# A change to a kernel

A Trainium2 kernel in Tile. Each change is traced through the code before it is run; then its result is given, and at the end why.

## The inputs

From the reference program:

~~~python
D_MODEL = 1024
BATCH = 1
SEQ = 2048
DEPTH = 1
CHUNK = 64
RWKV_HEADS = 16
RWKV_HEAD_DIM = 64
RWKV_WIDTH = RWKV_HEADS * RWKV_HEAD_DIM
DECAY_LORA = 64
ICLR_LORA = 64
S5_GROUPS = 32
S5_GROUP_DIM = 16
S5_WIDTH = S5_GROUPS * S5_GROUP_DIM
S5_STATE = 64
SHIFT_WIDTH = 3 * RWKV_WIDTH + DECAY_LORA + ICLR_LORA
IN_WIDTH = SHIFT_WIDTH + RWKV_WIDTH + 2 * S5_WIDTH + 2 * D_MODEL
SPLIT_POINTS = (SHIFT_WIDTH,
                SHIFT_WIDTH + RWKV_WIDTH,
                SHIFT_WIDTH + RWKV_WIDTH + S5_WIDTH,
                SHIFT_WIDTH + RWKV_WIDTH + 2 * S5_WIDTH,
                SHIFT_WIDTH + RWKV_WIDTH + 2 * S5_WIDTH + D_MODEL)
RWKV_SPLITS = (RWKV_WIDTH, 2 * RWKV_WIDTH, 3 * RWKV_WIDTH, 3 * RWKV_WIDTH + DECAY_LORA)
RMS_EPS = 1e-6
LNX_EPS = 64e-5
DT_MIN = 1e-3
DT_MAX = 1e-1
kernel_name = 'rwkv7_s5_gated_hybrid_block'
_first_inputs = setup_inputs
_narrow_inputs = setup_inputs
~~~

The reference program's inputs, by name, type and shape:

~~~text
x: float32 [1, 2048, 1024]
norm_g: float32 [1, 1024]
w_in: float32 [1, 1024, 7296]
mu_shift: float32 [1, 3200]
w0: float32 [1, 1024]
w_up: float32 [1, 64, 1024]
a0: float32 [1, 1024]
a_up: float32 [1, 64, 1024]
k_k: float32 [1, 1024]
k_a: float32 [1, 1024]
r_k: float32 [1, 16, 64]
lnx_g: float32 [1, 1024]
lnx_b: float32 [1, 1024]
lam_re: float32 [1, 32, 64]
lam_im: float32 [1, 32, 64]
log_dt: float32 [1, 32]
b_re: float32 [1, 32, 64, 16]
b_im: float32 [1, 32, 64, 16]
c_re: float32 [1, 32, 16, 64]
c_im: float32 [1, 32, 16, 64]
d_skip: float32 [1, 32, 16]
w_glu: float32 [1, 512, 1024]
b_glu: float32 [1, 1024]
p_a: float32 [1, 1024, 1024]
p_b: float32 [1, 512, 1024]
w_out: float32 [1, 1024, 1024]
final_g: float32 [1024]
~~~

## The kernel

This version passes the check below. Parts that the changes do not touch are left out, as marked.

~~~python
import math
from contextlib import ExitStack
import concourse.bass as bass
import concourse.tile as tile
from concourse import mybir
from concourse._compat import with_exitstack
from concourse.masks import make_identity
F32 = mybir.dt.float32
F32R = mybir.dt.float32r
AF = mybir.ActivationFunctionType
ALU = mybir.AluOpType
PSUM = bass.MemoryType.PSUM
DRAM = bass.MemoryType.DRAM
P = 128
T = 2048
D = 1024
NP = 8
TB = 512
NTB = T // TB
C = 64
NC = TB // C
G = 32
GB = 8
SC = 8
# ... lines 25 to 33 stand in the diff
@with_exitstack
def tile_rwkv7_s5_block(
    ctx: ExitStack,
    tc: tile.TileContext,
    x: bass.AP,
    norm_g: bass.AP,
    w_in: bass.AP,
# ... lines 41 to 65 left out
):
    nc = tc.nc
    pe, dve, act, pool, sp = nc.tensor, nc.vector, nc.scalar, nc.gpsimd, nc.sync
# ... lines 69 to 72 left out
    wp = ctx.enter_context(tc.tile_pool(name="wp", bufs=2))
    psg = ctx.enter_context(tc.tile_pool(name="psg", bufs=2, space=PSUM))
    psm = ctx.enter_context(tc.tile_pool(name="psm", bufs=3, space=PSUM))
# ... lines 76 to 87 left out
    def ctile(name, shape, dt=F32):
        return const.tile(shape, dt, tag=name, name=name)
# ... lines 90 to 92 left out
    ones = wp.tile([P, 4, P], F32, tag="raw", name="ones")[:, 0, :]
# ... lines 94 to 97 left out
    amask = ctile("amask", [P, 2, C])
# ... lines 99 to 109 left out
    mhalf = ctile("mhalf", [P, 1])
# ... lines 111 to 113 left out
    prows = wp.tile([P, 4, P], F32, tag="raw", name="prows")[0:93, 0, :]
    o = 0
    for src, n in ((mu_shift, 25), (w0, 8), (a0, 8), (k_k, 8), (k_a, 8), (r_k, 8), (lnx_g, 8), (lnx_b, 8), (d_skip, 4), (b_glu, 8)):
# ... lines 117 to 119 left out
        sp.dma_start(out=prows[o:o + n, :], in_=s.rearrange("(n p) -> n p", p=P))
        o += n
    pps = psm.tile([P, 512], F32, tag="m", name="pps")
    pe.transpose(pps[:, 0:93], prows, ident[0:93, 0:93])
    prm = ctile("prm", [P, 93])
    dve.tensor_copy(prm, pps[:, 0:93])
    pd = ctile("pd", [P, 25 + 8 * 4 + 8])
    dve.tensor_scalar(out=pd[:, 0:25], in0=prm[:, 0:25], scalar1=-1.0, scalar2=1.0, op0=ALU.mult, op1=ALU.add)
# ... lines 128 to 133 stand in the diff
    def omm(i):
        return pd[:, i:i + 1]
# ... lines 136 to 151 stand in the diff
            hi, lo = w[k // 4]
            pe.matmul(ps, hi[:, k % 4, :], xhi[:, k, :], start=(k == 0), stop=False)
            pe.matmul(ps, hi[:, k % 4, :], xlo[:, k, :], start=False, stop=False)
            pe.matmul(ps, lo[:, k % 4, :], xhi[:, k, :], start=False, stop=(k == nk - 1))
            if k % n == n - 1:
                yield 3 * n
    def gemm(ps, w, xs, nk):
        for _ in gemm_g(ps, w, xs, nk):
            pass
    def split(hi, lo, src, scale=None):
        if scale is None:
            act.copy(hi, src)
            dve.tensor_tensor(out=lo, in0=src, in1=hi.bitcast(F32), op=ALU.subtract)
        else:
            act.activation(out=hi, in_=src, func=AF.Copy, scale=scale)
            dve.scalar_tensor_tensor(out=lo, in0=src, scalar=scale, in1=hi.bitcast(F32), op0=ALU.mult, op1=ALU.subtract)
    with ExitStack() as ph1:
        one = ph1.enter_context(tc.tile_pool(name="one", bufs=1))
        up = ph1.enter_context(tc.tile_pool(name="up", bufs=2))
        u1 = ph1.enter_context(tc.tile_pool(name="u1", bufs=1))
        zp = ph1.enter_context(tc.tile_pool(name="zp", bufs=3))
        sm = ph1.enter_context(tc.tile_pool(name="sm", bufs=3))
        hp = ph1.enter_context(tc.tile_pool(name="hp", bufs=2))
        pst = ph1.enter_context(tc.tile_pool(name="pst", bufs=2, space=PSUM))
        pso = ph1.enter_context(tc.tile_pool(name="pso", bufs=1, space=PSUM))
        drx = ph1.enter_context(tc.tile_pool(name="drx", bufs=2, space=DRAM))
        carry = one.tile([P, 25], F32, tag="carry", name="carry")
        pool.memset(carry, 0.0)
# ... lines 180 to 210 stand in the diff
                    act.activation(out=junk, in_=xf, func=AF.Square, accum_out=ss[:, q:q + 1])
                dve.tensor_tensor(out=ss[:, 0:1], in0=ss[:, 0:1], in1=ss[:, 1:2], op=ALU.add)
                dve.tensor_scalar(out=ss[:, 0:1], in0=ss[:, 0:1], scalar1=1.0 / D, scalar2=1e-6, op0=ALU.mult, op1=ALU.add)
# ... lines 214 to 241 stand in the diff
                        for k in range(4):
                            kk_ = 4 * a + k
                            pe.matmul(ps, hi[:, k, :], xhi[:, kk_, :], start=(kk_ == 0), stop=False)
                            pe.matmul(ps, hi[:, k, :], xlo[:, kk_, :], start=False, stop=False)
                            pe.matmul(ps, lo[:, k, :], xhi[:, kk_, :], start=False, stop=(kk_ == 7))
# ... lines 247 to 261 stand in the diff
                shift(ps, zl, 24)
                act.activation(out=zl[0:64], in_=zl[0:64], func=AF.Tanh)
                XW[tb] = hp.tile([P, TB], F32R, tag="xw", name=f"xw{tb}")
                XA[tb] = hp.tile([P, TB], F32R, tag="xa", name=f"xa{tb}")
                act.copy(XW[tb][0:64], zl[0:64])
                act.copy(XA[tb][64:128], zl[64:128])
                dve.tensor_tensor(out=XW[tb][64:128], in0=zl[0:64], in1=XW[tb][0:64].bitcast(F32), op=ALU.subtract)
                dve.tensor_tensor(out=XA[tb][0:64], in0=zl[64:128], in1=XA[tb][64:128].bitcast(F32), op=ALU.subtract)
            return [Job(w_in[:, 3072:3200], tbs, f"lora{tbs[0]}", fin)]
        def rkv(p, tbs):
            jobs = []
            for i, key in enumerate(("r", "k", "v")):
                def fin(tb, ps, i=i, key=key):
                    dst = zp.tile([P, TB], F32, tag=key, name=f"z{key}{tb}_{p}")
                    shift(ps, dst, i * 8 + p)
                    Z[p, tb, key] = dst
                jobs.append(Job(w_in[:, i * D + p * P:i * D + (p + 1) * P], tbs, f"{key}{p}{tbs[0]}", fin))
            return jobs
        base = {"u": 4224, "ga": 3200, "gb": 4736, "ma": 5248, "mb": 6272}
        def extra(kind, i, tbs):
            c0 = base[kind] + i * P
            def fin(tb, ps):
                nm = f"{kind}{i}_{tb}"
                t = u1.tile([P, TB], F32, tag="sq", bufs=2, name="ex" + nm)
                if kind == "gb" or kind == "ga":
                    act.activation(out=t, in_=ps, func=AF.Tanh, scale=0.5)
                    dve.scalar_tensor_tensor(out=t, in0=t, scalar=1.0, in1=ps, op0=ALU.add, op1=ALU.mult)
                    pool.dma_start(out=(gb_d if kind == "gb" else ga_d)[tb][i * P:(i + 1) * P, :], in_=t)
                elif kind == "u":
                    act.copy(t.rearrange("p (s c) -> p c s", s=SC), ps.rearrange("p (c s) -> p c s", s=SC))
                    pool.dma_start(out=us_d[i][:, :, tb * 64:(tb + 1) * 64], in_=t.rearrange("p (s c) -> p s c", s=SC))
                else:
                    act.activation(out=t, in_=ps, func=AF.Tanh, scale=0.5)
                    dst = sa_d if kind == "ma" else sb_d
                    pool.dma_start(out=dst[tb][i * P:(i + 1) * P, :], in_=t)
            return Job(w_in[:, c0:c0 + P], tbs, f"{kind}{i}{tbs[0]}", fin)
        LW = {}
        def lora_w(p, half):
            n = f"_{p}_{half}"
            lraw = wp.tile([P, 2, P], F32, tag="lraw", bufs=1, name="lraw" + n)
            for i, src in enumerate((w_up, a_up)):
                for j in range(2):
                    sp.dma_start(out=lraw[64 * j:64 * j + 64, i, :], in_=src[0, :, p * P:(p + 1) * P])
            lhi = wp.tile([P, 2, P], F32R, tag="lhi", bufs=1, name="lhi" + n)
            llo = wp.tile([P, P], F32R, tag="llo", bufs=1, name="llo" + n)
            act.copy(lhi, lraw)
            for j in range(2):
                dve.tensor_tensor(out=llo[HS[j]], in0=lraw[HS[j], j, :], in1=lhi[HS[j], j, :].bitcast(F32), op=ALU.subtract)
            LW[p, half] = (lhi, llo)
        def prep1(p, tb):
            n = f"_{p}_{tb}"
            r, k, v = Z[p, tb, "r"], Z[p, tb, "k"], Z.pop((p, tb, "v"))
            xw, xa = XW[tb], XA[tb]
            u = U[p, tb] = dict(v=v)
            lhi, llo = LW[p, tb // 2]
            psi = psm.tile([P, TB], F32, tag="m", name="psi" + n)
            pe.matmul(psi, lhi[:, 1, :], xa, start=True, stop=False)
# ... lines 319 to 362 stand in the diff
            u = U[p, tb]
            po = u["po"]
            y = u1.tile([P, TB], F32, tag="y", name="y" + n)
            act.copy(y, po)
            u["y"] = y
        def post1b(p, tb):
            n = f"_{p}_{tb}"
            u = U[p, tb]
            sq = u1.tile([P, TB], F32, tag="ysq", name="ysq" + n)
            act.activation(out=sq, in_=u["y"], func=AF.Square)
# ... lines 373 to 418 stand in the diff
            y = u["y"]
            dve.scalar_tensor_tensor(out=y, in0=y, scalar=col(65, p), in1=u["rs"], op0=ALU.mult, op1=ALU.mult)
# ... lines 421 to 431 stand in the diff
                pas = [psm.tile([P, 4, 2 * C], F32, tag="m", name=f"A{n}_{c2}_{h}") for h in range(2)]
                for i in range(4):
                    c = 4 * c2 + i
                    for h in range(2):
# ... lines 436 to 442 stand in the diff
                            s0 = 64 * h + 32 * b
                            sp.dma_start(out=ld[h, b].rearrange("c s t -> s c t"), in_=at[s0:s0 + 32, :, h, 32 * b:32 * b + 32])
                yield
            ix = u1.tile([P, 32, 32], F32, tag="IX", name="IX" + n)
            ldf = ld.rearrange("h b c s t -> (h b c) s t")
            for q in range(4):
                sp.dma_start(out=ix[32 * q:32 * q + 32], in_=ldf)
            bt = up.tile([P, NC, 2, C], F32, tag="BT", name="BT" + n)
# ... lines 451 to 456 left out
            su = up.tile([P, NC, P], F32, tag="SU", name="SU" + n)
            u.update(su=su, at=at, bt=bt)
            pv = psm.tile([P, NC, C], F32, tag="m", name="pv" + n)
            for c in range(NC):
                for h in range(2):
                    pe.matmul(pv[HS[1 - h], c, :], v[HS[h], c * C:(c + 1) * C], cen[HS[h], HS[h]], start=True, stop=True)
            act.copy(su[64:128, :, 0:64], pv[64:128])
            act.copy(su[0:64, :, 64:128], pv[0:64])
# ... lines 465 to 483 stand in the diff
            for q in range(4):
                sp.dma_start(out=rdf[:, :, q, :], in_=rf[32 * q:32 * q + 32])
            r64 = up.tile([P, NC, C], F32, tag="R64", name="R64" + n)
            for h in range(2):
                for b in range(2):
                    s0 = 64 * h + 32 * b
                    sp.dma_start(out=r64[s0:s0 + 32, :, 32 * b:32 * b + 32], in_=rd[h, b].rearrange("c a q t -> (a q) c t"))
                pool.memset(r64[64 * h + 32:64 * h + 64, :, 0:32], 0.0)
# ... lines 492 to 501 stand in the diff
                    s0 = 64 * h
                    pe.matmul(pz[s0 + 32:s0 + 64, 32 * c:32 * c + 32], at[s0:s0 + 32, c, h, 32:64], t11[s0:s0 + 32, c, :], start=True, stop=True)
# ... lines 504 to 509 stand in the diff
            for c in range(NC):
                for h in range(2):
                    s0 = 64 * h
                    pe.matmul(pr[s0:s0 + 32, 32 * c:32 * c + 32], zt[s0 + 32:s0 + 64, c, :], r64[s0 + 32:s0 + 64, c, 32:64], start=True, stop=True)
            for h in range(2):
                s0 = 64 * h
                act.copy(r64[s0:s0 + 32, :, 32:64], pr[s0:s0 + 32, 0:256].rearrange("p (c t) -> p c t", t=32))
            yield
# ... lines 518 to 524 stand in the diff
                cur = su[:, c, :]
# ... lines 526 to 545 stand in the diff
                    pe.matmul(pn[HS[h], 0:C], bt[:, c, h, :], cur[:, HS[h]], start=True, stop=True)
                for h in range(2):
                    if c + 1 < NC:
                        nxt = su[HS[h], c + 1, HS[h]]
                    elif tb % 2 == 0:
                        nxt = U[p, tb + 1]["su"][HS[h], 0, HS[h]]
                    else:
                        nxt = ust[HS[h], p, :]
                    dve.scalar_tensor_tensor(out=nxt, in0=pn[HS[h], 0:C], scalar=dec[HS[h]], in1=us[HS[h]], op0=ALU.mult, op1=ALU.add)
                for h in range(2):
                    pe.matmul(oc[HS[h]], cur[:, HS[h]], at[:, c, h, C:2 * C], start=False, stop=True)
                yield
        units = [(p, tb) for half in range(2) for p in range(NP) for tb in (2 * half, 2 * half + 1)]
        NU = len(units)
        def drain(g):
            for _ in g:
                pass
        exs = [("u", i) for i in range(4)] + [("ga", 0), ("gb", 0), ("ga", 1), ("gb", 1), ("gb", 2), ("gb", 3)]
        rest = [("ma", i) for i in range(8)] + [("mb", i) for i in range(8)]
        for q in range(2, 8):
            exs += [("ga", q)] + rest[:2]
            rest = rest[2:]
        exs += rest
        h0, h1 = (0, 1), (2, 3)
        jobs = []
        it = iter(exs)
        def take(n, tbs):
            return [extra(*next(it), tbs) for _ in range(n)]
        pro = lora(h0) + rkv(0, h0)
        pro2 = take(6, h0) + rkv(1, h0)
        for q, ne in zip(range(2, 8), (3, 4, 4, 4, 4, 3)):
# ... lines 577 to 657 stand in the diff
        sw = ph2.enter_context(tc.tile_pool(name="s5w", bufs=1))
        s2 = ph2.enter_context(tc.tile_pool(name="s5x", bufs=2))
        ya = ph2.enter_context(tc.tile_pool(name="ya", bufs=1))
        psx = ph2.enter_context(tc.tile_pool(name="psx", bufs=1, space=PSUM))
        psy = ph2.enter_context(tc.tile_pool(name="psy", bufs=2, space=PSUM))
        drs = ph2.enter_context(tc.tile_pool(name="drs", bufs=1, space=DRAM))
        def tt(o_, a, b, op, e=None):
            (e or dve).tensor_tensor(out=o_, in0=a, in1=b, op=op)
        MU, AD, SU = ALU.mult, ALU.add, ALU.subtract
        def st(name, shape=None):
            return one.tile(shape or [P, G], F32, tag=name, name=name)
# ... lines 669 to 677 left out
        sp.dma_start(out=dt, in_=log_dt[0].partition_broadcast(P))
# ... lines 679 to 727 left out
        for _ in range(2):
            tt(rho, rho, rho, MU)
        er, ei = st("er"), st("ei")
        for _ in range(3):
# ... lines 732 to 750 left out
        for i, s in enumerate((c_re, c_im)):
            cr = s2.tile([P, 4, C], F32, tag="cload", name=f"cl{i}")
            sp.dma_start(out=cr, in_=s[0].rearrange("(a g) h p -> (g h) a p", a=4))
            for a in range(4):
                ps = psm.tile([P, 512], F32, tag="m", name=f"cps{i}_{a}")
                pe.transpose(ps[0:64, 0:P], cr[:, a, :], ident)
                src = ps[0:64, 0:P].rearrange("p (g h) -> p g h", h=16)
# ... lines 758 to 878 left out
        def stage_a(tb):
            hi = ya.tile([P, 8, TB], F32R, tag="yhi", name=f"yhi{tb}")
            lo = ya.tile([P, 8, TB], F32R, tag="ylo", name=f"ylo{tb}")
            for q in range(4):
                raw = s2.tile([P, 8, P], F32, tag="yraw", name=f"yraw{tb}_{q}")
# ... lines 884 to 886 left out
            for m in range(8):
# ... lines 888 to 890 left out
                sg = s2.tile([P, TB], F32, tag="sg", name=f"sg{m}_{tb}")
# ... lines 892 to 897 left out
    with ExitStack() as ph3:
        wo = ph3.enter_context(tc.tile_pool(name="wo", bufs=1))
        e2 = ph3.enter_context(tc.tile_pool(name="e2", bufs=2))
        e1 = ph3.enter_context(tc.tile_pool(name="e1", bufs=1))
        pso = ph3.enter_context(tc.tile_pool(name="psout", bufs=1, space=PSUM))
        fgb = wo.tile([P, D], F32, tag="fgb", name="fgb")
        sp.dma_start(out=fgb, in_=final_g.partition_broadcast(P))
        whi = wo.tile([P, 8, D], F32R, tag="wohi", name="wohi")
        wlo = wo.tile([P, 8, D], F32R, tag="wolo", name="wolo")
        for k in range(8):
            raw = e2.tile([P, 8, P], F32, tag="xres", name=f"woraw{k}")
# ... lines 909 to 911 left out
        for tb in range(NTB):
            hi = e1.tile([P, 4, TB], F32R, tag="yshi", name=f"yshi{tb}")
            lo = e1.tile([P, 4, TB], F32R, tag="yslo", name=f"yslo{tb}")
            for k in range(4):
                raw = e2.tile([P, TB], F32, tag="sgb", name=f"ysraw{tb}_{k}")
# ... lines 917 to 971 left out
def kernel(**inputs):
# ... lines 973 to 979 left out
    for name in _INS:
        a = _np.ascontiguousarray(inputs[name])
        arrays[f"in_{name}_dram"] = a
        args.append(nc.dram_tensor(f"in_{name}_dram", a.shape, _mybir.dt.from_np(a.dtype), kind="ExternalInput").ap())
    for i, (shape, dtype) in enumerate(_OUTS):
        dt = _mybir.dt.from_np(_np.dtype(dtype))
        args.append(nc.dram_tensor(f"out_{i}_dram", shape, dt, kind="ExternalOutput").ap())
# ... lines 987 to 991 left out
~~~

## The check

Each version is built for the chip and then run in the instruction-level simulator with its race detector on. The run must end, and the outputs must be finite and agree with the reference within bounds. A version can fail by a data race, a semaphore race, a deadlock, NaN or inf, wrong values, a read of memory that it has not written, or a refusal by the build. The simulator fills memory that was never written with NaN and refuses most reads of bytes that still belong to an earlier tile. Tile gives a tile its slot at its first write; tiles of one tag take their slots in the order in which the code first writes them, while other ready work may be reordered; a deadlock over slots is found when the kernel is built.

## Change 1, to the kernel above

~~~diff
--- before.py
+++ after.py
@@ -25,9 +25,9 @@
 NCH = T // SC
 EH = math.exp(-0.5)
 MAGIC = 12582912.0
-MANUAL = {mybir.EngineType.PE}
 RATE = 6.75
-SKIP = (6, 7, 15, 16, 17)
+SKIP = ()
+SOLVE = 4
 C1 = 6.28125
 C2 = 0.0019350051879882812
 C3 = 2.0 * math.pi - C1 - C2
@@ -128,6 +128,9 @@
     dve.tensor_scalar(out=pd[:, 25:41], in0=prm[:, 25:41], scalar1=0.5, scalar2=None, op0=ALU.mult)
     dve.tensor_scalar(out=pd[:, 41:49], in0=prm[:, 49:57], scalar1=0.5, scalar2=None, op0=ALU.mult)
     dve.tensor_scalar(out=pd[:, 49:57], in0=prm[:, 49:57], scalar1=-0.5, scalar2=1.0, op0=ALU.mult, op1=ALU.add)
+    pd2 = ctile("pd2", [P, 57])
+    dve.tensor_scalar(out=pd2[:, 41:49], in0=prm[:, 41:49], scalar1=0.5, scalar2=None, op0=ALU.mult)
+    dve.tensor_scalar(out=pd2[:, 49:57], in0=prm[:, 41:49], scalar1=-1.0, scalar2=None, op0=ALU.mult)
     dve.tensor_scalar(out=pd[:, 57:65], in0=prm[:, 85:93], scalar1=0.5, scalar2=None, op0=ALU.mult)
     def mu(i):
         return prm[:, i:i + 1]
@@ -136,16 +139,20 @@
     def col(base, i, tl=None):
         tl = prm if tl is None else tl
         return tl[:, base + i:base + i + 1]
-    def load_w(src, nk, name):
-        parts = []
+    def dma_w(src, nk, name):
+        raws = []
         for a in range(0, nk, 4):
             raw = wp.tile([P, 4, P], F32, tag="raw", name=f"raw_{name}_{a}")
             pool.dma_start(out=raw, in_=src[a * P:(a + 4) * P, :].rearrange("(k p) c -> p k c", p=P))
-            hi = wp.tile([P, 4, P], F32R, tag="whi", bufs=3, name=f"whi_{name}_{a}")
-            lo = wp.tile([P, 4, P], F32R, tag="wlo", bufs=3, name=f"wlo_{name}_{a}")
-            split(hi, lo, raw)
-            parts.append((hi, lo))
-        return parts
+            raws.append(raw)
+        return raws
+    def split_w(raw, name):
+        hi = wp.tile([P, 4, P], F32R, tag="whi", bufs=3, name=f"whi_{name}")
+        lo = wp.tile([P, 4, P], F32R, tag="wlo", bufs=3, name=f"wlo_{name}")
+        split(hi, lo, raw)
+        return hi, lo
+    def load_w(src, nk, name):
+        return [split_w(raw, f"{name}_{i}") for i, raw in enumerate(dma_w(src, nk, name))]
     def gemm_g(ps, w, xs, nk, n=2):
         xhi, xlo = xs
         for k in range(nk):
@@ -180,31 +187,30 @@
         ust = one.tile([P, NP, C], F32, tag="ust", name="ust")
         pool.memset(ust, 0.0)
         HS = (slice(0, 64), slice(64, 128))
-        selr = one.tile([P, 4, 32], F32, tag="selr", name="selr")
+        selr = one.tile([P, 32], F32, tag="selr", name="selr")
         pool.memset(selr, 0.0)
-        for q in range(3):
-            for h in range(2):
-                pool.memset(selr[HS[h], q, 2 * q + h:2 * q + h + 1], 1.0)
-        scv = one.tile([P, 2], F32, tag="scv", name="scv")
-        pool.memset(scv[0:64, 0:1], 1.0)
-        pool.memset(scv[64:128, 0:1], 1.0 / 64)
-        pool.memset(scv[0:64, 1:2], 0.0)
-        pool.memset(scv[64:128, 1:2], 64e-5)
+        for h in range(2):
+            pool.memset(selr[HS[h], h:h + 1], 1.0)
+        onec = one.tile([P, 1], F32, tag="onec", name="onec")
+        pool.memset(onec, 1.0)
         def c3(t):
             return t.rearrange("p (c t) -> p c t", t=C)
         H, XW, XA, Z, GT, U = {}, {}, {}, {}, {}, {}
         ngb = one.tile([P, D], F32, tag="ngb", name="ngb")
         sp.dma_start(out=ngb, in_=norm_g[0].partition_broadcast(P))
-        def phase_a(tb):
+        def phase_a(tb, early):
             hhi = hp.tile([P, 8, TB], F32R, tag="hhi", name=f"hhi{tb}")
             hlo = hp.tile([P, 8, TB], F32R, tag="hlo", name=f"hlo{tb}")
             H[tb] = (hhi, hlo)
-            for j in range(TB // P):
+            def front(j):
                 t0 = tb * TB + j * P
                 ss = sm.tile([P, 2], F32, tag="ss", name=f"ss_{tb}_{j}")
                 xs = []
                 for q in range(2):
-                    xf = wp.tile([P, 4, P], F32, tag="raw", name=f"x_{tb}_{j}_{q}").rearrange("p k c -> p (k c)")
+                    if early:
+                        xf = zp.tile([P, TB], F32, tag="rk"[q], name=f"x_{tb}_{j}_{q}")
+                    else:
+                        xf = u1.tile([P, TB], F32, tag="sq", bufs=2, name=f"x_{tb}_{j}_{q}")
                     sp.dma_start(out=xf, in_=x[t0:t0 + P, 512 * q:512 * q + 512])
                     xs.append(xf)
                     junk = psm.tile([P, 512], F32, tag="m", name=f"junk_{tb}_{j}_{q}")
@@ -214,28 +220,50 @@
                 pool.tensor_tensor(out=ss[:, 0:1], in0=ss[:, 0:1], in1=mhalf, op=ALU.pow)
                 for q in range(2):
                     dve.scalar_tensor_tensor(out=xs[q], in0=xs[q], scalar=ss[:, 0:1], in1=ngb[:, 512 * q:512 * q + 512], op0=ALU.mult, op1=ALU.mult)
-                yield
+                return xs
+            def back(j, xs):
                 for q in range(2):
                     ps = psm.tile([P, 4, P], F32, tag="m", name=f"tps_{tb}_{j}_{q}")
                     for i in range(4):
                         pe.transpose(ps[:, i, :], xs[q][:, i * P:(i + 1) * P], ident)
                     split(hhi[:, 4 * q:4 * q + 4, j * P:(j + 1) * P], hlo[:, 4 * q:4 * q + 4, j * P:(j + 1) * P], ps)
+            nx = front(0)
+            yield
+            for j in range(TB // P):
+                more = j + 1 < TB // P
+                if early:
+                    cur, nx = nx, front(j + 1) if more else None
+                    back(j, cur)
+                else:
+                    back(j, nx)
+                    yield
+                    nx = front(j + 1) if more else None
                 yield
         def shift(ps, dst, ci):
             act.activation(out=dst, in_=ps, func=AF.Copy, scale=omm(ci))
             dve.scalar_tensor_tensor(out=dst[:, 1:TB], in0=ps[:, 0:TB - 1], scalar=mu(ci), in1=dst[:, 1:TB], op0=ALU.mult, op1=ALU.add)
             dve.scalar_tensor_tensor(out=dst[:, 0:1], in0=carry[:, ci:ci + 1], scalar=mu(ci), in1=dst[:, 0:1], op0=ALU.mult, op1=ALU.add)
             act.copy(carry[:, ci:ci + 1], ps[:, TB - 1:TB])
+        late = []
+        def flush():
+            while late:
+                late.pop(0)()
         class Job:
             def __init__(self, src, tbs, name, fin):
-                self.src, self.tbs, self.name, self.fin, self.w = src, tbs, name, fin, None
-            def load(self):
-                if self.w is None:
-                    self.w = load_w(self.src, 8, self.name)
+                self.src, self.tbs, self.name, self.fin = src, tbs, name, fin
+                self.raws, self.w = None, []
+            def dma(self):
+                if self.raws is None:
+                    self.raws = dma_w(self.src, 8, self.name)
+            def split(self, i):
+                self.dma()
+                while len(self.w) <= i:
+                    self.w.append(split_w(self.raws[len(self.w)], f"{self.name}_{len(self.w)}"))
             def run(self):
-                self.load()
                 pss = [psg.tile([P, TB], F32, tag="g", name=f"p{self.name}_{tb}") for tb in self.tbs]
-                for a, (hi, lo) in enumerate(self.w):
+                for a in range(2):
+                    self.split(a)
+                    hi, lo = self.w[a]
                     for i, tb in enumerate(self.tbs):
                         xhi, xlo = H[tb]
                         ps = pss[i]
@@ -247,15 +275,41 @@
                             if k == 1:
                                 yield
                         if a == 1:
-                            self.fin(tb, ps)
+                            late.append(lambda tb=tb, ps=ps: self.fin(tb, ps))
                         yield
         class Free:
             def __init__(self, gen):
                 self.gen = gen
-            def load(self):
+            def dma(self):
+                pass
+            def split(self, i):
                 pass
             def run(self):
                 yield from self.gen
+        def stream(js):
+            none = Free(())
+            js = list(js) + [none, none]
+            js[0].split(1)
+            js[1].dma()
+            for i, j in enumerate(js[:-2]):
+                nxt, nx2 = js[i + 1], js[i + 2]
+                if isinstance(j, Free):
+                    nxt.split(1)
+                    for _ in j.run():
+                        flush()
+                        yield
+                    nx2.dma()
+                    continue
+                ny = 4 * len(j.tbs)
+                for y, _ in enumerate(j.run()):
+                    if y == ny // 4:
+                        nxt.split(0)
+                    if y == ny - 2:
+                        nxt.split(1)
+                        nx2.dma()
+                    flush()
+                    yield
+            flush()
         def lora(tbs):
             def fin(tb, ps):
                 zl = u1.tile([P, TB], F32, tag="sq", bufs=2, name=f"zl{tb}")
@@ -319,44 +373,48 @@
             pe.matmul(psi, llo[64:128, :], xa[64:128, :], start=False, stop=True)
             th = u1.tile([P, TB], F32, tag="tha", name="tha" + n)
             act.activation(out=th, in_=psi, func=AF.Tanh, bias=col(33, p, pd), scale=0.5)
-            sq = u1.tile([P, TB], F32, tag="sq", bufs=2, name="sq" + n)
-            act.activation(out=sq, in_=k, func=AF.Square, scale=col(41, p))
-            u["sq"] = sq
             psw = psm.tile([P, TB], F32, tag="m", name="psw" + n)
             pe.matmul(psw, lhi[:, 0, :], xw, start=True, stop=False)
             pe.matmul(psw, llo[0:64, :], xw[0:64, :], start=False, stop=True)
             g = u1.tile([P, TB], F32, tag="G", name="G" + n)
             act.activation(out=g, in_=psw, func=AF.Tanh, bias=col(25, p, pd), scale=0.5)
-            dve.tensor_scalar(out=g, in0=g, scalar1=-EH / 2, scalar2=-EH / 2, op0=ALU.mult, op1=ALU.add)
+            act.activation(out=g, in_=g, func=AF.Copy, bias=-EH / 2, scale=-EH / 2)
+            sq = u1.tile([P, TB], F32, tag="sq", bufs=2, name="sq" + n)
+            act.activation(out=sq, in_=k, func=AF.Square, scale=col(41, p))
+            yield
+            kh = u1.tile([P, TB], F32, tag="kh", name="kh" + n)
+            act.activation(out=kh, in_=th, func=AF.Identity, bias=col(49, p, pd), scale=col(41, p, pd))
             dve.tensor_tensor_scan(out=g, data0=smask.rearrange("p c t -> p (c t)"), data1=g, initial=0.0, op0=ALU.mult, op1=ALU.add)
+            dve.scalar_tensor_tensor(out=th, in0=th, scalar=1.0, in1=k, op0=ALU.add, op1=ALU.mult)
             eg = u1.tile([P, TB], F32, tag="eG", name="eG" + n)
             act.activation(out=eg, in_=g, func=AF.Exp)
-            dec = sm.tile([P, NC, 1], F32, tag="dec", name="dec" + n)
-            dve.tensor_copy(dec, c3(eg)[:, :, C - 1:C])
             en = g
             act.activation(out=en, in_=g, func=AF.Exp, scale=-1.0)
-            kh = u1.tile([P, TB], F32, tag="kh", name="kh" + n)
-            dve.tensor_scalar(out=kh, in0=th, scalar1=col(41, p, pd), scalar2=col(49, p, pd), op0=ALU.mult, op1=ALU.add)
+            yield
+            pss = psm.tile([P, TB], F32, tag="m", name="pss" + n)
+            for c in range(NC):
+                for h in range(2):
+                    pe.matmul(pss[HS[h], c:c + 1], sq[HS[h], c * C:(c + 1) * C], onec[HS[h], :], start=True, stop=True)
             dve.tensor_tensor(out=kh, in0=k, in1=kh, op=ALU.mult)
+            dd = sm.tile([P, NC], F32, tag="dd", name="dd" + n)
+            dve.tensor_scalar(out=dd, in0=pss[:, 0:NC], scalar1=1e-24, scalar2=None, op0=ALU.max)
+            dve.reciprocal(dd, dd)
+            yield
             bk = u1.tile([P, NC, 3, C], F32, tag="BK", name="BK" + n)
             dve.tensor_tensor(out=bk[:, :, 1, :], in0=c3(kh), in1=c3(en), op=ALU.mult)
             dve.scalar_tensor_tensor(out=kh, in0=r, scalar=col(57, p), in1=kh, op0=ALU.mult, op1=ALU.mult)
-            u["rk"] = kh
-            u["dec"] = dec
-            yield
-            ar = up.tile([P, NC, 2 * C], F32, tag="AR", name="AR" + n)
+            yield
+            dve.scalar_tensor_tensor(out=bk[:, :, 0, :], in0=c3(th), scalar=col(41, p, pd2), in1=c3(en), op0=ALU.mult, op1=ALU.mult)
+            act.copy(bk[:, :, 2, :], bk[:, :, 0, :])
+            yield
+            dec = sm.tile([P, NC, 1], F32, tag="dec", name="dec" + n)
+            dve.tensor_copy(dec, c3(eg)[:, :, C - 1:C])
+            ar = up.tile([P, NC, 2 * C], F32, tag="AR", bufs=3, name="AR" + n)
+            dve.scalar_tensor_tensor(out=ar[:, :, 1:C], in0=c3(k)[:, :, 1:C], scalar=col(49, p, pd2), in1=c3(eg)[:, :, 0:C - 1], op0=ALU.mult, op1=ALU.mult)
+            dve.tensor_scalar(out=ar[:, :, 0:1], in0=c3(k)[:, :, 0:1], scalar1=col(49, p, pd2), scalar2=None, op0=ALU.mult)
+            yield
             dve.tensor_tensor(out=ar[:, :, C:2 * C], in0=c3(r), in1=c3(eg), op=ALU.mult)
-            rn = u["rn"]
-            kk = rn
-            dve.scalar_tensor_tensor(out=kk, in0=k, scalar=col(41, p), in1=rn, op0=ALU.mult, op1=ALU.mult)
-            dve.scalar_tensor_tensor(out=ar[:, :, 1:C], in0=c3(kk)[:, :, 1:C], scalar=-1.0, in1=c3(eg)[:, :, 0:C - 1], op0=ALU.mult, op1=ALU.mult)
-            dve.tensor_scalar(out=ar[:, :, 0:1], in0=c3(kk)[:, :, 0:1], scalar1=-1.0, scalar2=None, op0=ALU.mult)
-            dve.scalar_tensor_tensor(out=kk, in0=th, scalar=1.0, in1=kk, op0=ALU.add, op1=ALU.mult)
-            dve.scalar_tensor_tensor(out=bk[:, :, 0, :], in0=c3(kk), scalar=0.5, in1=c3(en), op0=ALU.mult, op1=ALU.mult)
-            act.copy(bk[:, :, 2, :], bk[:, :, 0, :])
-            rkv_ = u["rkb"]
-            dve.tensor_tensor(out=rkv_, in0=rkv_, in1=v, op=ALU.mult)
-            u.update(bk=bk, ar=ar, rkv=rkv_)
+            u.update(rk=kh, dec=dec, dd=dd, bk=bk, ar=ar)
             yield
         def post1(p, tb):
             n = f"_{p}_{tb}"
@@ -373,46 +431,43 @@
             u["ysq"] = sq
             gt = GT[p, tb] = u1.tile([P, TB], F32, tag="gt", name="gt" + n)
             sp.dma_start(out=gt, in_=ga_d[tb][p * P:(p + 1) * P, :])
+        def bcast2(dst, src):
+            for h in range(2):
+                sp.dma_start(out=dst[HS[h]], in_=src[h].partition_broadcast(64))
         def sums(a, b, i):
             ps = psm.tile([P, TB], F32, tag="m", name=f"sums{i}")
-            srcs = [(0, U[a]["sq"]), (1, U[a]["rk"])] if a else []
             if b:
-                srcs.append((2, U[b]["ysq"]))
-            lo_, hi_ = 32 * srcs[0][0], 32 * srcs[-1][0] + 32
-            for q, t in srcs:
-                pe.matmul(ps[32 * q:32 * q + 32, :], selr[:, q, :], t, start=True, stop=True)
+                pe.matmul(ps[0:32, :], selr, U[b]["ysq"], start=True, stop=True)
+            if a:
+                pe.matmul(ps[32:64, :], selr, U[a]["rk"], start=True, stop=True)
             rows = u1.tile([P, TB], F32, tag="ysq", name=f"rows{i}")
-            for q, _ in srcs:
-                dve.tensor_copy(rows[32 * q:32 * q + 32], ps[32 * q:32 * q + 32]) if q != 1 else act.copy(rows[32:64], ps[32:64])
-            sd = drx.tile([6, TB], F32, tag="sd", name=f"sd{i}")
-            sd2 = drx.tile([4, TB], F32, tag="sd2", name=f"sd2{i}")
-            for q, _ in srcs:
-                sp.dma_start(out=sd[2 * q:2 * q + 2, :], in_=rows[34 * q:34 * q + 2, :])
-            cmp_ = sm.tile([P, 16], F32, tag="cmp", name=f"cmp{i}")
+            yield
+            sd = drx.tile([4, TB], F32, tag="sd", name=f"sd{i}")
+            sd2 = drx.tile([2, TB], F32, tag="sd2", name=f"sd2{i}")
+            if b:
+                dve.tensor_copy(rows[0:32], ps[0:32])
+                sp.dma_start(out=sd[0:2, :], in_=rows[0:2, :])
             if a:
-                sp.dma_start(out=cmp_[0:64], in_=sd[0:2].rearrange("r (a b) -> (r a) b", b=16))
+                act.copy(rows[32:64], ps[32:64])
+                sp.dma_start(out=sd[2:4, :], in_=rows[32:34, :])
             if b:
-                sp.dma_start(out=cmp_[64:128], in_=sd[4:6].rearrange("r (a b) -> (r a) b", b=16))
-            ps_ = slice(0 if a else 64, 128 if b else 64)
-            dve.tensor_scalar(out=cmp_[ps_], in0=cmp_[ps_], scalar1=scv[ps_, 0:1], scalar2=scv[ps_, 1:2], op0=ALU.mult, op1=ALU.add)
-            dve.tensor_scalar(out=cmp_[ps_], in0=cmp_[ps_], scalar1=1e-24, scalar2=None, op0=ALU.max)
-            pool.tensor_tensor(out=cmp_[ps_], in0=cmp_[ps_], in1=mhalf[ps_].to_broadcast([ps_.stop - ps_.start, 16]), op=ALU.pow)
+                cmp_ = sm.tile([P, 8], F32, tag="cmp", name=f"cmp{i}")
+                sp.dma_start(out=cmp_, in_=sd[0:2].rearrange("r (a b) -> (r a) b", b=8))
             if a:
-                sp.dma_start(out=sd2[0:2].rearrange("r (a b) -> (r a) b", b=16), in_=cmp_[0:64])
+                rkb = U[a]["rkb"] = up.tile([P, TB], F32, tag="rkv", bufs=3, name=f"rkb{i}")
+                bcast2(rkb, sd[2:4])
+            yield
             if b:
-                sp.dma_start(out=sd2[2:4].rearrange("r (a b) -> (r a) b", b=16), in_=cmp_[64:128])
+                dve.tensor_scalar(out=cmp_, in0=cmp_, scalar1=1.0 / 64, scalar2=64e-5, op0=ALU.mult, op1=ALU.add)
+                pool.tensor_tensor(out=cmp_, in0=cmp_, in1=mhalf.to_broadcast([P, 8]), op=ALU.pow)
+                sp.dma_start(out=sd2.rearrange("r (a b) -> (r a) b", b=8), in_=cmp_)
+                rs = U[b]["rs"] = u1.tile([P, TB], F32, tag="ysq", name=f"rs{i}")
+                bcast2(rs, sd2)
+            yield
             if a:
-                rn = u1.tile([P, TB], F32, tag="rn", name=f"rn{i}")
-                rkb = up.tile([P, TB], F32, tag="rkv", bufs=3, name=f"rkb{i}")
-                for h in range(2):
-                    sp.dma_start(out=rkb[HS[h]], in_=sd[2 + h].partition_broadcast(64))
-                    sp.dma_start(out=rn[HS[h]], in_=sd2[h].partition_broadcast(64))
-                U[a]["rn"], U[a]["rkb"] = rn, rkb
-            if b:
-                rs = u1.tile([P, TB], F32, tag="ysq", name=f"rs{i}")
-                for h in range(2):
-                    sp.dma_start(out=rs[HS[h]], in_=sd2[2 + h].partition_broadcast(64))
-                U[b]["rs"] = rs
+                rkv_ = U[a]["rkv"] = rkb
+                dve.tensor_tensor(out=rkv_, in0=rkb, in1=U[a]["v"], op=ALU.mult)
+            yield
         def post2(p, tb):
             n = f"_{p}_{tb}"
             u = U.pop((p, tb))
@@ -421,11 +476,11 @@
             dve.scalar_tensor_tensor(out=y, in0=u["rkv"], scalar=col(73, p), in1=y, op0=ALU.add, op1=ALU.add)
             dve.scalar_tensor_tensor(out=y, in0=y, scalar=0.5, in1=GT.pop((p, tb)), op0=ALU.mult, op1=ALU.mult)
             sp.dma_start(out=ya_d[tb][p * P:(p + 1) * P, :], in_=y)
-        am = amask.rearrange("p a t -> p (a t)").unsqueeze(1).to_broadcast([P, 4, 2 * C])
+        am = amask.rearrange("p a t -> p (a t)").unsqueeze(1)
         def prep2(p, tb):
             n = f"_{p}_{tb}"
             u = U[p, tb]
-            bk, ar, v = u["bk"], u["ar"], u["v"]
+            bk, ar, v, dd = u["bk"], u["ar"], u["v"], u["dd"]
             at = up.tile([P, NC, 2, 2 * C], F32, tag="AT", name="AT" + n)
             ld = drx.tile([2, 2, NC, 32, 32], F32, tag="ld", name="ld" + n)
             for c2 in range(NC // 4):
@@ -436,7 +491,12 @@
                         pe.matmul(pas[h][:, i, :], bk[HS[h], c, h:h + 2, :].rearrange("p a s -> p (a s)"), ar[HS[h], c, :], start=True, stop=True)
                 cs_ = slice(4 * c2, 4 * c2 + 4)
                 for h in range(2):
-                    dve.tensor_tensor(out=at[:, cs_, h, :], in0=pas[h], in1=am, op=ALU.mult)
+                    o_ = HS[1 - h]
+                    for i in range(4):
+                        c = 4 * c2 + i
+                        act.activation(out=at[HS[h], c, h, 0:C], in_=pas[h][HS[h], i, 0:C], func=AF.Copy, scale=dd[HS[h], c:c + 1])
+                    dve.tensor_tensor(out=at[o_, cs_, h, 0:C], in0=pas[h][o_, :, 0:C], in1=am[o_, :, 0:C].to_broadcast([C, 4, C]), op=ALU.mult)
+                    dve.tensor_tensor(out=at[:, cs_, h, C:2 * C], in0=pas[h][:, :, C:2 * C], in1=am[:, :, C:2 * C].to_broadcast([P, 4, C]), op=ALU.mult)
                 if c2 == 1:
                     for h in range(2):
                         for b in range(2):
@@ -465,19 +525,19 @@
             if tb % 2 == 0:
                 for h in range(2):
                     pool.tensor_copy(su[HS[h], 0, HS[h]], ust[HS[h], p, :])
-            yield
             rf = u1.tile([P, 8, 32], F32, tag="RF", name="RF" + n)
             tm = u1.tile([P, 8, 32], F32, tag="TM", name="TM" + n)
             pool.memset(rf, 0.0)
             for q in range(4):
                 pool.memset(rf[32 * q:32 * q + 32].rearrange("p a t -> p (a t)")[:, q:q + 36 * 7 + 1:36], 1.0)
+            yield
             for s in range(31):
                 na, nt = s // 4 + 1, 31 - s
                 dve.tensor_tensor(
                     out=tm[:, 0:na, 0:nt], in0=rf[:, 0:na, s:s + 1].to_broadcast([P, na, nt]),
                     in1=ix[:, s:s + 1, s + 1:32].to_broadcast([P, na, nt]), op=ALU.mult)
                 dve.tensor_tensor(out=rf[:, 0:na, s + 1:32], in0=rf[:, 0:na, s + 1:32], in1=tm[:, 0:na, 0:nt], op=ALU.add)
-                if s % 6 == 5:
+                if s % SOLVE == SOLVE - 1:
                     yield
             rd = drx.tile([2, 2, NC, 8, 4, 32], F32, tag="rd", name="rd" + n)
             rdf = rd.rearrange("h b c a q t -> (h b c) a q t")
@@ -492,10 +552,12 @@
             u["r64"] = r64
             yield
             yield
+            yield
             t11 = u1.tile([P, NC, 32], F32, tag="TM", name="T11" + n)
             zt = u1.tile([P, NC, 32], F32, tag="RF", name="ZT" + n)
             for h in range(2):
                 dve.transpose(t11[64 * h:64 * h + 32], r64[64 * h:64 * h + 32, :, 0:32])
+            yield
             pz = psm.tile([P, TB], F32, tag="m", name="pz" + n)
             for c in range(NC):
                 for h in range(2):
@@ -504,6 +566,7 @@
             for h in range(2):
                 s0 = 64 * h + 32
                 act.copy(zt[s0:s0 + 32].rearrange("p c t -> p (c t)"), pz[s0:s0 + 32, 0:256])
+            for h in range(2):
                 pool.tensor_copy(at[HS[h], :, h, 0:C], ar[HS[h], :, 0:C])
             yield
             pr = psm.tile([P, TB], F32, tag="m", name="pr" + n)
@@ -518,7 +581,7 @@
         def scan(p, tb):
             n = f"_{p}_{tb}"
             u = U[p, tb]
-            ar, at, r64, bt, decs, su = (u[k] for k in ("ar", "at", "r64", "bt", "dec", "su"))
+            ar, at, r64, bt, decs, dd, su = (u[k] for k in ("ar", "at", "r64", "bt", "dec", "dd", "su"))
             po = u["po"] = pso.tile([P, TB], F32, tag="o", name="po" + n)
             for c in range(NC):
                 dec = decs[:, c, :]
@@ -526,20 +589,20 @@
                 px = pst.tile([P, 512], F32, tag="st", name=f"px{n}_{c}")
                 for h in range(2):
                     pe.matmul(px[HS[h], 0:C], at[:, c, h, 0:C], cur[:, HS[h]], start=True, stop=True)
-                oc = po[:, c * C:(c + 1) * C]
-                for h in range(2):
-                    pe.matmul(oc[HS[h]], cur[HS[h], HS[h]], ar[HS[h], c, C:2 * C], start=True, stop=False)
-                us = sm.tile([P, C], F32, tag="us", name=f"us{n}_{c}")
-                for h in range(2):
-                    pool.tensor_scalar(out=us[HS[h]], in0=cur[HS[h], HS[h]], scalar1=dec[HS[h]], scalar2=None, op0=ALU.mult)
                 rh = sm.tile([P, C], F32, tag="rh", name=f"rh{n}_{c}")
                 dve.tensor_copy(rh, px[:, 0:C])
+                us = sm.tile([P, C], F32, tag="us", name=f"us{n}_{c}")
+                for h in range(2):
+                    pool.tensor_scalar(out=us[HS[h]], in0=cur[HS[h], HS[h]], scalar1=dec[HS[h]], scalar2=None, op0=ALU.mult)
                 yield
+                oc = po[:, c * C:(c + 1) * C]
+                for h in range(2):
+                    pe.matmul(oc[HS[h]], cur[HS[h], HS[h]], ar[HS[h], c, C:2 * C], start=True, stop=False)
                 pu = pst.tile([P, 512], F32, tag="st", name=f"pu{n}_{c}")
                 for h in range(2):
                     pe.matmul(pu[HS[h], 0:C], r64[HS[h], c, :], rh[HS[h]], start=True, stop=True)
-                dve.tensor_copy(cur[0:64, 0:64], pu[0:64, 0:C])
-                act.copy(cur[64:128, 64:128], pu[64:128, 0:C])
+                dve.tensor_scalar(out=cur[0:64, 0:64], in0=pu[0:64, 0:C], scalar1=dd[0:64, c:c + 1], scalar2=None, op0=ALU.mult)
+                act.activation(out=cur[64:128, 64:128], in_=pu[64:128, 0:C], func=AF.Copy, scale=dd[64:128, c:c + 1])
                 yield
                 pn = pst.tile([P, 512], F32, tag="st", name=f"pn{n}_{c}")
                 for h in range(2):
@@ -577,81 +640,59 @@
             jobs += take(ne, h0) + rkv(q, h0)
         xs = list(it)
         jobs += [extra(*e, (0,)) for e in xs]
-        jobs += [Free(phase_a(2))] + [extra(*e, (1,)) for e in xs]
-        jobs += lora((2,)) + rkv(0, (2,)) + [Free(phase_a(3))] + lora((3,)) + rkv(0, (3,))
+        jobs += [Free(phase_a(2, False))] + [extra(*e, (1,)) for e in xs]
+        jobs += lora((2,)) + rkv(0, (2,)) + [Free(phase_a(3, False))] + lora((3,)) + rkv(0, (3,))
         it = iter(exs)
         for q, ne in zip(range(1, 8), (2, 4, 3, 4, 3, 4, 3)):
             jobs += take(ne, h1) + rkv(q, h1)
         jobs += take(len(list(exs)) - 23, h1)
-        def stream(js):
-            for i, j in enumerate(js):
-                j.load()
-                g = j.run()
-                first = True
-                for _ in g:
-                    if first and i + 1 < len(js):
-                        js[i + 1].load()
-                    first = False
-                    yield
-        with tc.manual_schedule(engines=MANUAL):
+        with tc.manual_schedule():
             for tb in h0:
-                drain(phase_a(tb))
+                drain(phase_a(tb, True))
             drain(stream(pro))
-            gm = stream(pro2)
+            gm = stream(pro2 + jobs)
             lora_w(0, 0)
-            p1 = prep1(*units[0])
-            next(p1)
-            sums(units[0], None, "s0")
-            for _ in range(16):
-                next(gm, None)
-            drain(p1)
-            p2 = prep2(*units[0])
-            for i in range(24):
-                next(p2, None)
-                next(gm, None)
-                next(gm, None)
-                if i == 18:
-                    p1 = prep1(*units[1])
-                    next(p1)
-                if i == 20:
-                    sums(units[1], None, "s1")
-            drain(p2)
-            drain(gm)
-            gm = stream(jobs)
+            for _ in prep1(*units[0]):
+                next(gm)
+                next(gm)
             credit = 0.0
             rate = RATE * 4 / 24
-            for n in range(NU + 1):
-                sc = scan(*units[n]) if n < NU else iter(())
-                p2 = prep2(*units[n + 1]) if n + 1 < NU else iter(())
+            none = iter(())
+            for n in range(-1, NU + 1):
+                sc = scan(*units[n]) if 0 <= n < NU else none
+                p2 = prep2(*units[n + 1]) if n + 1 < NU else none
                 a = units[n + 2] if n + 2 < NU else None
-                b = units[n - 1] if 1 <= n <= NU else None
+                b = units[n - 1] if 1 <= n else None
+                a2 = units[n + 1] if n + 1 < NU else None
+                p1, sg = none, none
                 for slot in range(24):
-                    if slot == 0:
-                        drain(p1)
-                        if b:
-                            post1(*b)
+                    if slot == 0 and b:
+                        post1(*b)
+                    if slot == 1 and b:
+                        post1b(*b)
                     next(sc, None)
                     if slot >= 1 and slot not in SKIP:
                         next(p2, None)
-                    if slot == 22 and b:
+                    if slot == 3 and (a2 or b):
+                        sg = sums(a2, b, f"{n}")
+                    if slot in (3, 4, 7, 11):
+                        next(sg, None)
+                    if slot == 10 and b:
                         post2(*b)
                     if slot == 5 and a and a[1] % 2 == 0:
                         lora_w(a[0], a[1] // 2)
+                    if slot == 13 and a:
+                        while (*a, "v") not in Z:
+                            next(gm)
+                        p1 = prep1(*a)
+                    next(p1, None)
                     credit += rate
                     while credit >= 1:
                         credit -= 1
                         next(gm, None)
-                    if slot == 12 and a:
-                        while (*a, "v") not in Z:
-                            next(gm)
-                        p1 = prep1(*a)
-                        next(p1)
-                    if slot == 13 and b:
-                        post1b(*b)
-                    if slot == 15 and (a or b):
-                        sums(a, b, f"{n}")
                 drain(sc)
                 drain(p2)
+                drain(p1)
             drain(gm)
     with ExitStack() as ph2:
         one = ph2.enter_context(tc.tile_pool(name="s5one", bufs=1))
~~~

### Trace

1. The hunks, in order.
- Constants: `MANUAL` goes, `SKIP` becomes empty, `SOLVE = 4`.
- `pd2` [128,57] is added, with columns 41:57 written.
- `load_w` is divided into `dma_w` and `split_w` (tags `raw`, `whi`, `wlo`).
- `selr` becomes [128,32], `onec` replaces `scv`, and `phase_a` takes its x tiles from `zp` or from tag `sq`.
- `Job` gains `dma`/`split` and a deferred `fin`. `Free` and `stream` follow it.
- `prep1` now computes `dd` per token from a PSUM column sum. `AR` gets three buffers and tag `rn` goes.
- `sums` becomes a four-part generator.
- `prep2` scales with `dd` and masks only part of `at`. `scan` scales `pu` by `dd`.
- The driver runs `stream(pro2 + jobs)`, starts at n = -1, and moves `post1b` from slot 13 to slot 1 and `post2` from 22 to 10.

2. Parameters. The `prows` order puts k_k at 41:49 and k_a at 49:57. So `pd2[:, 41:49]` is 0.5·k_k and `pd2[:, 49:57]` is -k_k. Reads `col(41, p, pd2)` and `col(49, p, pd2)` with p = 0..7 reach columns 41 to 56, all written.

3. Does removing `rn` alter the mathematics? `pss[HS[h], c:c + 1]` contracts 64 channels of `sq` with `onec`, so its partition is the token s, and `dd` is 1/max(sum, 1e-24), the square of the old norm factor. With unnormalised a and b, the solve is p_t = rhs_t + Σ dd_s (b_s·a_t) p_s, and the true b·u product needs dd_s·p_s. For head h the b rows of `at` are HS[h], because `bk[HS[h], c, h:h + 2, :]` is (b,k) for h=0 and (k,b) for h=1. They are scaled by `dd[HS[h], c:c + 1]`, and `pu` is scaled on the way into `cur`. The algebra agrees.

4. Is the missing mask on at[HS[h], :, h, 0:C] harmful? The solve reads `ix[:, s:s + 1, s + 1:32]`, strictly above the diagonal, and `pz` reads rows 0:32 against columns 32:64, wholly above it. Afterwards `pool.tensor_copy(at[HS[h], :, h, 0:C], ar...)` replaces the region. The k rows are still masked. Closed.

5. Legality. `pss` is fp32 in one bank and is read by `dve` with one PSUM tensor input. `pool` touches only SBUF in `us` and `cmp_`. ScalarE takes scale and bias as immediates or [P,1] operands, as the Trainium skill's "ScalarE: Activation LUTs" states. The moved `oc` matmul still comes before the overwrite of `cur` by `pu`, and its column group opens and closes alone in `po`.

6. Weight slots. `raw` has two slots and `whi` three. A job on two blocks yields 8 times. At y=2, `nxt.split(0)` takes the third `whi`. At y=6 the a=0 matmuls, ended at y=3, have freed one for `nxt.split(1)`, and only then does `nx2.dma()` refill `raw`. For one block, y=1 and y=2 do the same. Across a `Free`, `nxt.split(1)` runs before its loop. No circular wait.

7. `sums`. Tag `ysq` passes from `ysq` (slot 1) through `rows` (slot 4) to `rs` (slot 7), read in `post2` (slot 10). `rkv` has three live tiles for three buffers. `rk` was made by `prep1` one round earlier. Closed.

8. The job stream is paced by credit, so each reader of a job's result must be placed against a count G of `next(gm)` calls. `rate` is 6.75·4/24 = 1.125. `prep1(*units[0])` has 7 yields, giving 14 steps. After S slots, G = 14 + floor(1.125·S) + forced steps.

9. Stream positions. `pro2` has 9 jobs of 8 yields and ends at 72. q=2 ends at 120, q=3..6 at 176, 232, 288, 344, and q=7 at 392. Of 32 `exs`, 28 are used, so `xs` has 4: block 0 ends at 408, `phase_a(2, False)` (9 yields) at 417, block 1 at 433. `lora((2,))` ends at 437, `rkv(0, (2,))` at 449, `phase_a(3, False)` at 458, and the block 3 lora and rkv at 474. Then `take(2, h1) + rkv(1, h1)` ends at 514.

10. Forced steps from `while (*a, "v") not in Z`. A two-block v job delivers its first block at its sixth yield.
- n=0, slot 13: S=37, G=55, needed 70, so 15 are forced.
- n=2: G=124, needed 118.
- n=8: G=286, needed 286.
- n=10: S=277, G=340, needed 342, so 2 are forced.
- n=12: G=396, needed 390.
- n=14: S=373, G=450, needed 449.
- n=15: G=477, needed 474.
- n=16: S=421, G=504, needed 512, so 8 are forced.

Forced total through n=16: 25.

11. Do `xw` and `zp` slots survive this pace? XW[2] is written at 437, after `prep1(7,0)` is begun at n=12 with G=396. v(1,3) at 514 reuses the slot of v(0,2), whose readers are issued at n=15. Both close.

12. What feeds the moved `post1b`? It issues `sp.dma_start(out=gt, in_=ga_d[tb][p * P:(p + 1) * P, :])`. For the first half: ga0 is written by G=40 and read at n=1, and ga2 by 136 and read at n=5. ga7 is written by 352 and read at n=15. These close.

13. The second half. units[16] is (0, 2), so `b = units[n - 1]` gives it at n=17, and `if slot == 1 and b: post1b(*b)` runs before that slot's credit. S = 18·24 + 1 = 433, floor(487.125) = 487, so G = 14 + 25 + 487 = 526.

14. Where is ga0 for block 2 produced? `it = iter(exs)` restarts. The first take of 2 is u0, u1. The next take of 4 is u2, u3, ga0, gb0. This group starts at 514: u2 ends at 522, u3 at 530, and ga0's `fin(2)` is flushed at its sixth yield, 536. Could block 2 of `ga_d` have been written earlier? Every earlier gate job has tbs `h0`, `(0,)` or `(1,)`. So `ga_d[2]` has no write in the code at 526. The read stands ten steps ahead of its only producer.

15. Check against the passing code, whose `jobs` stream began at n=0 from position 72. At n=17, slot 13, it had passed 17·24 + 13 = 421 slots, plus the current one for a call placed after the credit: floor(422·1.125) = 474, position 546. Its `phase_a` has 8 yields each, so ga0's block 2 arrives at 534. It had 12 steps in hand, and the move to slot 1 takes them away. A dependency tracker orders this read only after writes already traced, so it cannot be held for a later one.

16. The late `phase_a` shares tag `sq` with `prep1` at n=14 (G=450). There the Square waits for x's transposes in the next step, and `pss` is issued before `back(1)`. No cycle appears in the printed lines.

17. Ranking. The certain fault is the load of `gt` for unit (0, 2) from `ga_d[2]`, fixed by emission order on every schedule. Those bytes were never written. The allocation of `ga_d` is left out, but no printed line fills block 2 first. The forecast is a read of unwritten memory.

Verdict before the run: it reads memory that it has not written, or goes out of bounds (chance of passing: 6 in 100).

### Result

The version deadlocked.

~~~text
DeadlockException: Deadlock detected!
Tile x_3_1_1_12328 (needed by I-12329, InstDMACopy from kernel.py::214) is waiting for a slot of tag 'sq' of pool 'u1' (bufs=2); all of that tag's slots are held by sq_0_2_12293, x_3_1_0_12324.
If the tiles on a line above must be live at the same time, raise bufs= for their tag or give some of them another tag.
  line 1028, in kernel: with _tile.TileContext(nc) as tc:
~~~

## Trying a fix

The DMA into `x_3_1_1` waits for tag `sq`, whose two slots hold `sq_0_2` and `x_3_1_0`. `prep1(0, 2)` starts in round 14, slot 13, at G=450. Its first part writes `sq_0_2`, step 451 runs `back(0)`, its second part yields, and step 452 runs `front(1)`, which needs both slots. Only the third part, in slot 15, reads `sq_0_2`; its `pss` follows `junk_3_1_1` in tag `m`, and that junk needs `x_3_1_1`: a cycle. Change 1 put x into `sq` and left `sq` open over yields. Keeping Square and `pss` in one part would still fail with a front outstanding. `sq` needs a slot the stream never takes: `gt` is free from slot 10 to slot 1. Steps 13 and 14 hold too: `ga_d[2]` is read at 526 and written at 536, so `ga0` must come earlier.

~~~diff
--- before.py
+++ after.py
@@ -380,5 +380,5 @@
             act.activation(out=g, in_=psw, func=AF.Tanh, bias=col(25, p, pd), scale=0.5)
             act.activation(out=g, in_=g, func=AF.Copy, bias=-EH / 2, scale=-EH / 2)
-            sq = u1.tile([P, TB], F32, tag="sq", bufs=2, name="sq" + n)
+            sq = u1.tile([P, TB], F32, tag="gt", name="sq" + n)
             act.activation(out=sq, in_=k, func=AF.Square, scale=col(41, p))
             yield
@@ -624,5 +624,5 @@
             for _ in g:
                 pass
-        exs = [("u", i) for i in range(4)] + [("ga", 0), ("gb", 0), ("ga", 1), ("gb", 1), ("gb", 2), ("gb", 3)]
+        exs = [("ga", 0)] + [("u", i) for i in range(4)] + [("gb", 0), ("ga", 1), ("gb", 1), ("gb", 2), ("gb", 3)]
         rest = [("ma", i) for i in range(8)] + [("mb", i) for i in range(8)]
         for q in range(2, 8):
~~~

In tag `gt`, Square waits only for the previous `post2`, and the next gate load only for `pss`; both come earlier in code, and no space is added. Tag `sq` then serves the stream alone. With `ga0` first, its block 2 is written at step 480, before the read at 526. The tightest later gate is `ga2`, written at 632 and read at 636. What remains is a fault beyond the deadlock, in code never reached, or in the new scaling by `dd`. Chance of passing: 79 in 100.

The patched version passed the check.

The patched version passed the check and was not run on a chip. The patch cures the cycle. It gives up the second buffer of the `prep1` square and the old place of `ga0`. "must come earlier" is too strong: a forced step like that for `v` would also do. "`sq` needs a slot the stream never takes" is too strong as well: the message also names raising `bufs`, and a third buffer for `sq` was not tried. No run tested the job order alone. `post1b` still relies on counts: `ga2` of block 2 has four steps in hand.

## Why change 1 failed

Tiles of one tag are first written in code order, by the check's rule for Tile. A reader whose output shares a tag with an earlier tile therefore waits for that tile's inputs. Before the change x lay in `wp`'s tag `raw`, so an open `sq` held back no x load.

For the gate the rule is that a read of DRAM is ordered only after writes already traced. The old slot 13 and the old step count put `post1b` behind the write. The build stopped before that read was judged, so its effect was not seen.

On a chip. The build stops while the instructions are being ordered, so no program exists and nothing reaches a chip.

The trace in hindsight. The forecast was wrong at step 16. It found the shared tag and the round, then closed with "`pss` is issued before `back(1)`". That order is true, but the decisive neighbour is `front(1)` at step 452. Only the first pair of x tiles was tested against `prep1`; the next pair was not. Listing the first writes of tag `m` from slot 13 would have shown both junk tiles of `front(1)` ahead of `pss`.

Steps 13 to 15 recount correctly. The patched version moves the write to step 480, ahead of the read. Step 17 was wrong to forecast this fault as the result, since a slot deadlock stops the build before any memory is read.

To carry over. When a load moves onto a tag shared with an interleaved generator, check each trip for a tile of the other user whose last reader is emitted later. Then follow that reader's own output tag, since an earlier tile of that tag may depend on the new load.
